# A change to a kernel

A Trainium2 kernel in raw Bass. Each change is traced through the code before it is run; then its result is given, and at the end why.

## The inputs

From the reference program:

~~~python
D_MODEL = 1024
BATCH = 1
SEQ = 512
DEPTH = 2
N_A_LAYERS = DEPTH // 2
N_B_LAYERS = DEPTH - N_A_LAYERS
CHUNK = 128
GMLP_WIDTH = 2 * D_MODEL
GMLP_GROUPS = 16
GMLP_GROUP_DIM = GMLP_WIDTH // GMLP_GROUPS
N_HEADS = 16
HEAD_DIM = D_MODEL // N_HEADS
Q_BLOCK = 128
FFN_HIDDEN = -(-8 * D_MODEL // (3 * 256)) * 256
EPS = 1e-6
DEPTH_2 = 1
D_PLE = 256
M_HEADS = 4
M_QK = 128
M_V = 256
M_WIDTH = M_HEADS * M_V
M_CHUNK = 64
CONV_W = 4
A_HEADS = 8
A_DH = 64
A_WIDTH = A_HEADS * A_DH
IDX_HEADS = 8
IDX_DH = 64
TOPK_MAX = 256
REL_BUCKETS = 32
REL_MAX_DIST = 128
D_MIX = M_WIDTH + A_WIDTH
PROJ_SIZES = [
    M_HEADS * M_QK,
    M_HEADS * M_QK,
    M_WIDTH,
    M_WIDTH,
    M_WIDTH,
    2 * M_HEADS,
    A_WIDTH,
    A_WIDTH,
    A_WIDTH,
    A_WIDTH,
    IDX_HEADS * IDX_DH,
    IDX_DH,
    IDX_HEADS,
]
PROJ_TOTAL = int(sum(PROJ_SIZES))
SPLIT_POINTS = [int(v) for v in np.cumsum(PROJ_SIZES)[:-1]]
_drawn_inputs = setup_inputs
def setup_inputs(seed=0):
    out = dict(first_inputs(seed))
    for name, value in second_inputs(seed + 1).items():
        if name != "x":
            out[name + "_2"] = value
    return out
def setup_inputs(seed=0):
    import zlib
    import numpy as np
    out = dict(_drawn_inputs(seed))
    spreads = {}
    factors = {'pre_mix_g': 2.991,
     'post_ffn_g': 2.735,
     'a_b_in': 8.0,
     'a_ln_g': 8.0,
     'a_ln_b': 48.082,
     'kv_ada_b': 7.92,
     'kv_norm_g': 3.852,
     'k_norm_g': 8.0,
     'b_q_norm_g': 6.575,
     'rel_bias_2': 3.218,
     'm_norm_2': 3.551}
    for name, (base, spread) in spreads.items():
        noise = np.random.default_rng([zlib.crc32(name.encode()), seed]).standard_normal(out[name].shape)
        drawn = base * np.exp(spread * noise) if base else spread * noise
        out[name] = __import__('jax').numpy.asarray(drawn.astype(out[name].dtype))
    for name, factor in factors.items():
        out[name] = (out[name] * factor).astype(out[name].dtype)
    return out
~~~

## The kernel

This version passes the check below. Parts that the changes do not touch are left out, as marked.

~~~python
from contextlib import ExitStack
import numpy as np
import concourse.bass as bass
from concourse import mybir
from concourse.alu_op_type import AluOpType as ALU
F32 = mybir.dt.float32
F32R = mybir.dt.float32r
ACT = mybir.ActivationFunctionType
ds = bass.ds
P = 128
T = 512
NB = T // P
# ... lines 13 to 28 left out
KU = 4
RING = 4
REL_BUCKETS, REL_MAX_DIST = 32, 128
ADA_UNITS = ((0, 0), (0, 1), (2, 0), (2, 1), (1, 0), (1, 1), (3, 0), (3, 1))
ADA_HALF = 512
# ... lines 34 to 53 left out
class Stage:
    def __init__(self, name, iters, kchunks, reader, token_major=False, second=None, wide=False):
        self.name, self.iters, self.reader, self.token_major, self.wide = name, iters, reader, token_major, wide
        ku = KU // 2 if wide else KU
# ... lines 58 to 84 left out
def build_program(nc, io):
    S = number_stages()
    ctx = ExitStack()
    with ctx:
        def sem(name):
            return ctx.enter_context(nc.semaphore(name))
        base = 16512
        cursor = [base]
        def place(name, shape, dt=F32, at=None):
            size = int(np.prod(shape[1:])) * 4
            if at is None:
                at = cursor[0]
                cursor[0] += (size + 31) // 32 * 32
            return nc.alloc_sbuf_tensor_at(name, shape, dt, offset=at)
        K = 1024
        ring_at = cursor[0]
        raw = place("raw", [P, RING, KU, COLS])
        w_lo = place("w_lo", [P, RING, KU, COLS], F32R, at=ring_at)
        w_hi = place("w_hi", [P, RING, KU, COLS], F32R)
# ... lines 104 to 110 left out
        ones = place("ones", [P, P])
# ... lines 112 to 122 left out
        c_act = place("c_act", [P, 8])
# ... lines 124 to 129 left out
        stats = place("stats", [P, NB, 8, 6])
        m_stat = place("m_stat", [P, 5, MH, NB], at=stat_at)
        moments = place("moments", [P, NB, 2])
        sq_at = cursor[0]
        sq = place("sq", [P, 2, T])
        sq_lo = place("sq_lo", [P, 2, T], F32R, at=sq_at)
        sq_hi = place("sq_hi", [P, 2, T], F32R, at=cursor[0])
        ada_wide = place("ada_wide", [P, ADA_WIDE], at=cursor[0])
        inv_diag = place("inv_diag", [P, NB, P])
        gate_row = place("gate_row", [P, T])
        tmp = place("tmp", [P, 4, T])
        iw = place("iw", [P, NB, IH])
        mt = place("mt", [P, 2, NB, MH])
        kvbf = place("kvbf", [16, 1])
        bgate = place("bgate", [MH, 2])
        rel = place("rel", [REL_BUCKETS, AH])
        best = place("best", [P, 8])
        spacer = place("spacer", [P, 8])
        negmax = place("negmax", [P, 2, NB])
        rowsum = place("rowsum", [P, 2, NB])
        rowinv = place("rowinv", [P, 2, NB])
        sel = place("sel", [MH, MH, P])
        ph = cursor[0]
        room = 229344 - ph
        assert room >= 98 * K, room
        ada_raw = place("ada_raw", [P, 2, ADA_WIDE], at=ph + 88 * K)
        u = place("u", [P, GC, T], at=ph)
        y_hi = place("y_hi", [P, GC, T], F32R, at=ph)
        v = place("v", [P, NB, GW], at=ph + 32 * K)
# ... lines 159 to 164 stand in the diff
        ws_t = place("ws_t", [P, 16, P], at=ph + 64 * K)
        b_in = place("b_in", [P, GW], at=ph + 72 * K)
        q_bias = place("q_bias", [P, 16, P], at=ph + 80 * K)
        rows = place("rows", [P, 3, P], at=ph + 80 * K)
        c_row = place("c_row", [DC, P], at=ph + 81 * K + K // 2)
        act_hi = place("act_hi", [P, FC, T], F32R, at=ph)
        act_lo = place("act_lo", [P, FC, T], F32R, at=ph + 44 * K)
        xs_down = place("xs_down", [P, NB, D], at=ph + 16 * K)
        k_fox = place("k_fox", [P, DC, T], at=ph)
        q_fox = place("q_fox", [P, DC, T], at=ph + 16 * K)
        v_fox = place("v_fox", [P, NB, D], at=ph + 32 * K)
        gate = place("gate", [P, DC, T], at=ph + 48 * K)
        fx = {
            "rb": place("fox_rb", [P, 2, T], at=ph + 64 * K), "mb": place("fox_mb", [P, 2, 1280], at=ph + 68 * K),
            "mask": place("fox_mask", [P, 1280], at=ph + 78 * K),
            "o": place("fox_o", [P, NB, D], at=h_at),
            "p": place("fox_p", [P, 2, 1280], at=h_at + 16 * K), "pT": place("fox_pT", [P, 1280], at=h_at + 26 * K),
        }
        gl_f = place("gl_f", [16, 5, T], at=ph + 83 * K)
        wf_raw = place("wf_raw", [P, DC, P], at=ph + 68 * K)
        wf_lo = place("wf_lo", [P, DC, P], F32R, at=ph + 68 * K)
        wf_hi = place("wf_hi", [P, DC, P], F32R, at=ph + 72 * K)
        og_hi = place("og_hi", [P, DC, T], F32R, at=ph)
        og_lo = place("og_lo", [P, DC, T], F32R, at=ph + 16 * K)
        xs_fox = place("xs_fox", [P, NB, D], at=ph + 48 * K)
        x_kept = place("x_kept", [P, DC, T], at=ph + 48 * K)
        mq = place("mq", [P, MH, T], at=ph)
        mk = place("mk", [P, MH, T], at=ph + 8 * K)
# ... lines 193 to 203 left out
        XW, X_IF, X_FG, X_IW = 2 * P, P, P + 32, P + 64
        xw_raw = place("xw_raw", [P, DC, XW], at=ph)
        xw_lo = place("xw_lo", [P, DC, XW], F32R, at=ph)
        xw_hi = place("xw_hi", [P, DC, XW], F32R, at=ph + 87 * K)
        xpad = place("xpad", [P, 2, 516], at=ph + 87 * K + 4608)
        m_e = place("m_e", [P, 1280], at=ph + 92 * K)
        m_s = place("m_s", [P, 2, 1280], at=h_at + 5 * K + K // 2)
        hm = place("hm", [P, NB, MH * MV], at=h_at + 16 * K)
        dx = {
            "rb": place("dsa_rb", [P, 2, T], at=gain_at), "mb": place("dsa_mb", [P, 2, 1280], at=ph + 87 * K),
            "p": place("dsa_p", [P, 2, 1280], at=ph + 16 * K), "pT": place("dsa_pT", [P, 1280], at=ph + 26 * K),
            "o": place("dsa_o", [P, NB, AH * 64], at=h_at + 8 * K), "mask": dmask,
        }
        mix_hi = place("mix_hi", [P, 12, T], F32R, at=ph)
        mix_lo = place("mix_lo", [P, 12, T], F32R, at=ph + 50 * K)
        pt_hi = place("pt_hi", [P, 2, T], F32R, at=ph + 24 * K)
        pt_lo = place("pt_lo", [P, 2, T], F32R, at=ph + 28 * K)
        row_u = place("row_u", [AH, UROW], at=ph + 92 * K)
        one_hot = place("one_hot", [REL_BUCKETS, UROW], at=ph + 44 * K)
        acc = ctx.enter_context(nc.psum_tensor("acc", [P, 2, 2, T], F32))
        ms = ctx.enter_context(nc.psum_tensor("ms", [P, T], F32))
        ada_ps = ctx.enter_context(nc.psum_tensor("ada_ps", [P, T], F32))
        aux = ctx.enter_context(nc.psum_tensor("aux", [P, 2, T], F32))
        landed = [sem(f"w_landed{s}") for s in range(RING)]
        w_split_hi = sem("w_split_hi")
        w_split = sem("w_split")
        w_used = sem("w_used")
        acc_read = {"act": sem("acc_read_act"), "dve": sem("acc_read_dve")}
# ... lines 232 to 238 stand in the diff
        par_in, ws_in, b_in_in, q_bias_in, gates_in = (sem(n) for n in (
            "par_in", "ws_in", "b_in_in", "q_bias_in", "gates_in"))
        wf_in, fox_nd_out, xw_in, one_hot_in, rel_u_out, p_landed = (sem(n) for n in (
            "wf_in", "fox_nd_out", "xw_in", "one_hot_in", "rel_u_out", "p_landed"))
        stored, consts, par_t, par_ok, c_ok, xt_ps = (sem(n) for n in (
            "stored", "consts", "par_t", "par_ok", "c_ok", "xt_ps"))
        x_ready, ada_used, ada_ready, ada_sum, ada_col, sq_ready = (sem(n) for n in (
            "x_ready", "ada_used", "ada_ready", "ada_sum", "ada_col", "sq_ready"))
        sum_ready, std_ready, t_ready, h_hi, h_ready = (sem(n) for n in (
            "sum_ready", "std_ready", "t_ready", "h_hi", "h_ready"))
        sg_ready, a_hi, act_ready, ws_masked, wst_ps, wst_ready = (sem(n) for n in (
            "sg_ready", "a_hi", "act_ready", "ws_masked", "wst_ps", "wst_ready"))
        v_added, v_gelu, ln_moments, ln_std, v_norm, r_ps = (sem(n) for n in (
            "v_added", "v_gelu", "ln_moments", "ln_std", "v_norm", "r_ps"))
        r_read, mix_ps, mix_read, hsq_ready, hs_ps, hstd = (sem(n) for n in (
            "r_read", "mix_ps", "mix_read", "hsq_ready", "hs_ps", "hstd"))
        kq_ready, sw_zero, sw_split_hi, sw_split, f_ps, f_read = (sem(n) for n in (
            "kq_ready", "sw_zero", "sw_split_hi", "sw_split", "f_ps", "f_read"))
        ls_abs, ls_log, fox_d_ready, og_ps = (sem(n) for n in (
            "ls_abs", "ls_log", "fox_d_ready", "og_ps"))
        xw_ps, xw_read, iw_ps, ix_ps, ix_relu, ix_added = (sem(n) for n in (
            "xw_ps", "xw_read", "iw_ps", "ix_ps", "ix_relu", "ix_added"))
        xpad_zero, xpad_ready, conv_ready, conv_used, u_ps = (sem(n) for n in (
            "xpad_zero", "xpad_ready", "conv_ready", "conv_used", "u_ps"))
        y_ps = sem("y_ps")
        row_u_ready, dmask_ready, mz_ready, ogate_ready, fg_ready, em_ready = (sem(n) for n in (
            "row_u_ready", "dmask_ready", "mz_ready", "ogate_ready", "fg_ready", "em_ready"))
        mt_ps, mt_ready, mk_scaled, gb_ps, gb_ready, qk_ps = (sem(n) for n in (
            "mt_ps", "mt_ready", "mk_scaled", "gb_ps", "gb_ready", "qk_ps"))
        m_e_ready, m_s_ready, num_ps, r_ready, hm_sq, hm_ready = (sem(n) for n in (
            "m_e_ready", "m_s_ready", "num_ps", "r_ready", "hm_sq", "hm_ready"))
        mix_t, p_t, bdiag_ready, gain_ps, out_ready, hm_std, hm_scaled, diag_ready, ada_first_ps, v_norm_act, ln_ready, gain_ready = (sem(n) for n in (
            "mix_t", "p_t", "bdiag_ready", "gain_ps", "out_ready", "hm_std", "hm_scaled", "diag_ready", "ada_first_ps", "v_norm_act", "ln_ready", "gain_ready"))
        for kind, a in (("fox", fx), ("dsa", dx)):
            a["rb_in"] = [sem(f"{kind}_rb_in{e}") for e in range(2)]
            for n in ("mb_ready", "s_ps", "lg_ready", "e_ready", "t_ps", "pt_act", "pt_dve", "o_ps", "o_read", "sum_read"):
                a[n] = sem(f"{kind}_{n}")
        fx.update(q=q_fox, k=k_fox, v=v_fox, pairs=NH // 2, toeplitz=False, rb_dmas=1, mb_free=None,
                  banks_free=((acc_read["act"], 2 + S["gate"].read0 + S["gate"].groups),), late_banks=(), t_banks=())
        dx.update(q=aq, k=ak, v=av, pairs=AH // 2, toeplitz=True, rb_dmas=P // REL_COPIES, mb_free=(m_s_ready, NB * MH + 1),
                  banks_free=((hm_ready, NB * (MH - 1) + 2),), late_banks=((hm_ready, NB * (MH - 1) + 3),), t_banks=((hm_ready, NB * MH + 1),))
# ... lines 280 to 348 left out
        def ada_unit_home(s):
            return ada_first[:, s] if s < 2 else ada_next[:, 5 if s == 2 else s - 3]
# ... lines 351 to 362 left out
        def load_stage(sp, name, ada=None, unroll=False, skip=0):
# ... lines 364 to 386 left out
        OUT_BANKS = [[bank(0), bank(1), bank(2), bank(3)], [aux[:, 0, :], aux[:, 1, :], ms[:], ada_ps[:]]]
        GAIN_BANKS = [(aux[:, 0, :], aux[:, 1, :])] * 2 + [(ms[:], ada_ps[:]), (aux[:, 0, :], aux[:, 1, :])]
        XB_BANKS = [(bank(0), aux[:, 0, :]), (bank(1), aux[:, 1, :]), (aux[:, 0, :], aux[:, 1, :]), (ms[:], ada_ps[:])]
        XT_BANKS = [aux[:, 0, :], aux[:, 1, :], bank(2), bank(3)]
        IX_BANKS = [aux[:, 0, :], aux[:, 1, :], ms[:], ada_ps[:]]
        IX_HOMES = [tmp[:, 0, :], tmp[:, 1, :], inv_diag[:].rearrange("p b t -> p (b t)"), gate_row[:]]
        AHEAD_BANKS = [bank(0), bank(1), bank(2), bank(3)]
        OG_BANKS = AHEAD_BANKS + [ada_ps[:], aux[:, 0, :], aux[:, 1, :], ms[:]]
        MIX_BANKS = AHEAD_BANKS + [aux[:, k % 2, :] for k in range(4, 12)]
        M_BANKS = [aux[:, 0, :], aux[:, 1, :], ada_ps[:], bank(3)]
# ... lines 397 to 402 left out
        XG_BANKS = [ms[:], ada_ps[:]]
        LAST_BANKS = [aux[:, 0, :], aux[:, 1, :], ms[:], ada_ps[:]]
# ... lines 405 to 409 left out
        S_BANKS = [[bank(0)[:, 0:P], bank(2)[:, 0:T // 2], bank(0)[:, P:T], bank(1)],
                   [bank(3)[:, 0:P], bank(2)[:, T // 2:T], bank(3)[:, P:T], ada_ps[:]]]
# ... lines 412 to 423 left out
        def attention_sp(sp, a, source, pairs=None):
# ... lines 425 to 431 left out
        def attention_pool(pool, a, part):
            def body(i):
                for e in range(2):
# ... lines 435 to 440 left out
                    for b in range(NB):
                        lo = (NB - 1 - b) * P if a["toeplitz"] else 0
                        last = pool.tensor_tensor(a["mb"][:, e, OFF[b]:OFF[b] + WIDTH[b]], a["rb"][:, e, lo:lo + WIDTH[b]],
                                                  a["mask"][:, OFF[b]:OFF[b] + WIDTH[b]], ALU.add)
# ... lines 445 to 546 left out
        def attention_dve(dve, a, ahead, chunks, beside=lambda i: None):
# ... lines 548 to 551 left out
            def soft(i, part):
                for b, e in L_PARTS[part]:
# ... lines 554 to 560 left out
                    dve.tensor_tensor_reduce(a["p"][:, e, cols], S_BANKS[e][b], a["mb"][:, e, cols], -1.0, 3e38,
                                             ALU.add, ALU.min, negmax[:, e, b:b + 1]).then_inc(a["lg_ready"], 1)
# ... lines 563 to 630 left out
        def split_hi(act, st, i, j, units=slice(None)):
            for x, (_, nk) in list(enumerate(st.units[j]))[units]:
                s = slot_of(st, i, j, x)
                act.wait_ge(landed[s], landed_value(st, i, j, x))
                part = slice(0, KU if st.wide else nk)
                act.activation(w_hi[:, s, part, :], raw[:, s, part, :], ACT.Copy).then_inc(w_split_hi, 1)
        def split_lo(eng, st, i, j, units=slice(None)):
            for x, (_, nk) in list(enumerate(st.units[j]))[units]:
                s = slot_of(st, i, j, x)
                eng.wait_ge(w_split_hi, unit_no(st, i, j, x) + 1)
                part = slice(0, KU if st.wide else nk)
# ... lines 642 to 656 left out
        def _(sp):
            sp.dma_start(c_row[:], io["c"][0].rearrange("(k p) -> k p", p=P)).then_inc(c_in, 16)
            def ada_unit(n):
                wide, half = ADA_UNITS[n]
                rows_k = ada_w[0][4 * P * half:4 * P * (half + 1), ADA_HALF * wide:ADA_HALF * (wide + 1)]
                sp.dma_start(ada_unit_home(n), rows_k.rearrange("(k p) n -> p k n", p=P)).then_inc(ada_in[n], 16)
            for b in range(NB):
                sp.dma_start(x_tok[:, b, :], io["x"][0, b * P:(b + 1) * P, :]).then_inc(x_in[b], 16)
            ada_unit(0)
            ada_unit(1)
            def rows128(a):
                return a.rearrange("(j p) -> j p", p=P)
            def par_row(dst, src):
                sp.dma_start(dst, src).then_inc(par_in, 16)
            for r, name in ((0, "pre_mix_g"), (16, "post_mix_g"), (32, "pre_ffn_g"), (48, "post_ffn_g")):
                par_row(rows[r:r + 16, 1, :], io[name].rearrange("l (j p) -> (l j) p", p=P))
            for r, a in ((64, io["kv_norm_g"]), (72, io["norm_in_2"][0]), (80, io["norm_final_2"]),
                         (88, io["a_b_in"][0, 0:GW])):
                par_row(rows[r:r + a.shape[0] // P, 1, :], rows128(a))
            for r, a in ((0, io["ada_b"][0]), (48, io["kv_ada_b"]), (64, io["ada_b"][1])):
                par_row(rows[r:r + a.shape[0] // P, 0, :], rows128(a))
            par_row(rows[0:32, 2, :], io["conv_w_2"][0].rearrange("w (j p) -> (w j) p", p=P))
            for half in range(2):
                par_row(rows[32:33, 2, half * 64:half * 64 + 64], io["k_norm_g"].rearrange("(a d) -> a d", a=1))
                par_row(rows[33:34, 2, half * 64:half * 64 + 64], io["b_q_norm_g"])
            for r, a in ((34, io["a_ln_g"][0]), (50, io["a_ln_b"][0]), (66, io["m_norm_2"][0])):
                par_row(rows[r:r + a.shape[0] // P, 2, :], rows128(a))
            ada_unit(2)
            load_unit(sp, S["mlp_v"], src_of["mlp_v"], 0, 0, 0)
            ada_unit(3)
            sp.wait_ge(ada_in[0], 16)
            ada_unit(4)
            load_unit(sp, S["mlp_v"], src_of["mlp_v"], 0, 1, 0)
            sp.wait_ge(ada_in[2], 16)
            ada_unit(5)
            ada_unit(6)
            sp.wait_ge(ada_in[3], 16)
            ada_unit(7)
            for g in range(2):
# ... lines 696 to 701 stand in the diff
                         io["a_b_s"][0].rearrange("g t -> (g t)").rearrange("(a n) -> a n", a=1).broadcast_to([P, GW])) \
                .then_inc(q_bias_in, 16)
            def par(dst, src, s):
                sp.dma_start(dst, src).then_inc(s, 16)
            par(kvbf[:], io["kv_b_f"].rearrange("(h a) -> h a", a=1), gates_in)
            for a in range(2):
                par(bgate[:, a:a + 1], io["b_gate_2"][0, a * MH:(a + 1) * MH].rearrange("(h a) -> h a", a=1), gates_in)
            par(rel[:], io["rel_bias_2"], gates_in)
            ada_slot_load(sp, 0)
            load_stage(sp, "mlp_v", skip=2, unroll=True)
            load_stage(sp, "mlp_u", unroll=True)
            def load_out(name, slots):
                st = S[name]
                for g in range(2):
                    for x in range(len(st.units[g])):
                        load_unit(sp, st, src_of[name], 0, g, x)
                        if (g, x) in slots:
                            ada_slot_load(sp, slots[g, x])
            load_out("mlp_out", {(0, 4): 16, (0, 6): 17, (1, 0): 18, (1, 2): 19})
            def gu0_ada(i, j):
                if 2 * i + j:
                    ada_slot_load(sp, 19 + 2 * i + j)
            load_stage(sp, "gu0", gu0_ada, unroll=True)
            ada_slot_load(sp, 19 + S["gu0"].groups)
            load_out("down0", {(0, 4 + n): 42 + n for n in range(6)})
            load_stage(sp, "k")
            sp.wait_ge(sw_zero, 1)
            sp.dma_start(wf_raw[:, :, 0:NH], io["kv_w"][:, 2 * D:2 * D + NH].rearrange("(k p) n -> p k n", p=P)).then_inc(wf_in, 16)
            for name in ("v", "q"):
                load_stage(sp, name)
# ... lines 732 to 778 left out
        def _(act):
            act.nop().then_inc(acc_read["act"], 2)
            act.wait_ge(c_ps, 1)
            act.activation(head_ones_r[:], head_ones[:], ACT.Copy)
            act.activation(c_act[:], aux[:, 0, 0:DC], ACT.Silu).then_inc(c_ok, 1)
# ... lines 784 to 873 left out
            def keep_chunk(k):
                act.wait_ge(xt_ps, k + 1)
                act.activation(x_first[:, k, :], XT_BANKS[k % len(XT_BANKS)], ACT.Copy).then_inc(kept_ready, 1)
            for k in range(KU):
                keep_chunk(k)
            split_hi(act, S["mlp_v"], 0, 0, slice(0, 1))
            for k in range(KU):
                keep_chunk(KU + k)
# ... lines 882 to 886 left out
            hi_chunks("h0", KU, hh, KU)
# ... lines 888 to 956 left out
            def v_epilogue(st, i, j):
                if (i, j) == (1, 1):
                    log_sigmoid(gl_f[:, 1, :], 1)
                    hi_chunks("h2", KU, hh, free=lambda k: S["q"].unit0 - 1 + RING)
# ... lines 961 to 964 left out
            hi_chunks("h2", DC - KU, hh, KU, free=lambda k: S["q"].unit0 + RING)
# ... lines 966 to 993 left out
            def ixq_epilogue(st, i, j):
                scaled_epilogue(ixq, 64.0 ** -0.5)(st, i, j)
                if j == 0:
                    act.wait_ge(xw_in, 16 * 5)
                    for k in (0, KU):
                        act.activation(xw_hi[:, k:k + KU, :], xw_raw[:, k:k + KU, :], ACT.Copy).then_inc(sw_split_hi, 1)
# ... lines 1000 to 1124 left out
        def _(pool):
# ... lines 1126 to 1128 left out
            pool.memset(ones[:], 1.0)
# ... lines 1130 to 1183 left out
            lo_chunks("h0", KU, hh, hl, KU)
# ... lines 1185 to 1238 left out
            def split_xw(st, i, j):
                if j == 0:
                    for n, k in enumerate((0, KU)):
                        pool.wait_ge(sw_split_hi, 2 + n)
                        pool.tensor_tensor(xw_lo[:, k:k + KU, :], xw_raw[:, k:k + KU, :], xw_hi[:, k:k + KU, :].bitcast(F32),
# ... lines 1244 to 1268 left out
        def _(pe):
            pe.nop().then_inc(w_used, RING)
            def products(out, pairs, first, last, check=False):
                for n, (w, x) in enumerate(pairs):
                    ins = pe.matmul(out, w, x, start=first and n == 0, stop=last and n == len(pairs) - 1, skip_group_check=check)
                return ins
            def gemm(name, hi, lo, ready, ready0, after=None, unroll=False, second=None, before_chunk=None, n=None, iters=None, start=0):
                st = S[name]
                before = STAGES[STAGES.index(st) - 1] if st.group0 else None
                def body(i):
                    for j in range(2):
# ... lines 1280 to 1284 left out
                        for x, (k0, nk) in enumerate(st.units[j]):
                            s = slot_of(st, i, j, x)
                            pe.wait_ge(w_split, unit_no(st, i, j, x) + 1)
                            for kk in range(nk):
                                k = k0 + kk
# ... lines 1290 to 1292 left out
                                if st.token_major:
                                    for b in range(NB):
                                        blk = slice(b * P, (b + 1) * P)
                                        wh, wl = w_hi[:, s, kk, :], w_lo[:, s, kk, :]
                                        ins = products(sums_tok(j)[:, b, :], ((a_hi[:, k, blk], wh), (a_hi[:, k, blk], wl), (a_lo[:, k, blk], wh)),
                                                       k == 0 and b % 2 == 0, k == kc - 1, True)
                                else:
                                    for m in range(2):
                                        col = slice(m * P, (m + 1) * P)
                                        wh, wl = w_hi[:, s, kk, col], w_lo[:, s, kk, col]
# ... lines 1303 to 1319 left out
            def first_pair(st, before, hi, lo, ready, ready0, after, before_chunk, n):
                for half in range(2):
                    tokens = slice(2 * P * half, 2 * P * (half + 1))
                    for j in range(2):
# ... lines 1324 to 1328 left out
                        for x, (k0, nk) in enumerate(st.units[j]):
# ... lines 1330 to 1332 left out
                            for kk in range(nk):
                                k = k0 + kk
                                if half and before_chunk:
                                    before_chunk(0, j, k)
                                for m in range(2):
                                    col = slice(m * P, (m + 1) * P)
                                    wh, wl = w_hi[:, s, kk, col], w_lo[:, s, kk, col]
# ... lines 1340 to 1348 left out
            def gemm_out(n, name, hi, lo, ready, ready0, before_chunk=None, free=(), apart=False):
# ... lines 1350 to 1352 left out
                def multiply(g, x, kk, b):
                    s, k = slot_of(st, 0, g, x), units[x][0] + kk
                    wh, wl = wide_slot(w_hi, s)[:, kk, :], wide_slot(w_lo, s)[:, kk, :]
                    return products(OUT_BANKS[g][b], ((hi(k, b), wh), (hi(k, b), wl), (lo(k, b), wh)), k == 0, k == kc - 1)
                def inputs(g, x, kk):
                    k = units[x][0] + kk
                    if kk == 0:
# ... lines 1360 to 1370 left out
                for x in range(len(units)):
# ... lines 1372 to 1379 left out
                    else:
                        for kk in range(2):
                            inputs(0, x, kk)
                            for b in range(NB):
                                ins = multiply(0, x, kk, b)
# ... lines 1385 to 1389 left out
                for x in range(head):
                    for kk in range(2):
                        inputs(1, x, kk)
                        for b in range(NB):
                            ins = multiply(1, x, kk, b)
                    ins.then_inc(w_used, 1)
                entered = set()
                def block_unit(b, x):
                    for kk in range(2):
                        if x not in entered:
                            inputs(1, x, kk)
                        ins = multiply(1, x, kk, b)
                    entered.add(x)
# ... lines 1403 to 1408 left out
                block_unit(1, c3).then_inc(y_ps, 1)
                block_unit(2, c0)
                block_unit(3, c0).then_inc(w_used, 1)
                block_unit(2, c1)
                x_block(n, 0, XS[n])
                block_unit(3, c1).then_inc(w_used, 1)
                block_unit(2, c2)
                x_block(n, 1, XS[n])
                block_unit(2, c3).then_inc(y_ps, 1)
                block_unit(3, c2).then_inc(w_used, 1)
                block_unit(3, c3).then_inc(w_used, 1)
            def wide_columns(q):
                pe.wait_ge(ada_ready, q + 1)
                if q:
                    pe.wait_ge(ada_col, q)
                for m in range(ADA_WIDE // P):
                    ins = pe.matmul(ada_ps[:, m:m + 1], ada_wide[:, m * P:(m + 1) * P], ones[:, 0:1], start=True, stop=True)
                ins.then_inc(ada_sum, 1)
            def wide_beside(slot0):
                def before_chunk(i, j, k):
                    slot = slot0 + 2 * i + j
                    if k == 2 and slot % 4 == 0 and slot:
                        wide_columns(slot // 4 - 1)
                return before_chunk
            def unit_columns(n):
                wide, half = ADA_UNITS[n]
                out = (ms if n < 4 else ada_ps)
                pe.wait_ge(ada_in[n], 16)
                for k in range(KU):
# ... lines 1438 to 1446 stand in the diff
                    ins = pe.matmul(GAIN_BANKS[n][half], ones[:], gain_row[:, half * T:(half + 1) * T], start=True, stop=True)
                ins.then_inc(gain_ps, 1)
            def first_to_features(k0, k1):
                for k in range(k0, k1):
                    if k >= len(XT_BANKS):
                        pe.wait_ge(kept_ready, k - len(XT_BANKS) + 1)
                    for b in range(NB):
                        ins = pe.matmul(XT_BANKS[k % len(XT_BANKS)][:, b * P:(b + 1) * P], x_tok[:, b, k * P:(k + 1) * P], inv_diag[:, b, :],
                                        start=True, stop=True)
                    ins.then_inc(xt_ps, 1)
            pe.wait_ge(consts, 1)
            pe.wait_ge(c_in, 16)
            pe.transpose(aux[:, 0, 0:DC], c_row[:], ident[0:DC, 0:DC]).then_inc(c_ps, 1)
            pe.wait_ge(c_ok, 1)
            unit_columns(0)
            pe.wait_ge(diag_ready, 1)
            first_to_features(0, 2)
            pe.wait_ge(par_in, 16 * 19)
            for n, r in enumerate((112, 104, 74)):
                pe.transpose(bank(1 + n)[:, 0:r], rows[0:r, n, :], ident[0:r, 0:r]).then_inc(par_t, 1)
            unit_columns(1)
            pe.wait_ge(par_ok, 3)
            first_to_features(2, 4)
            unit_columns(2)
            unit_columns(3)
            first_to_features(KU, DC)
            WS_BANKS = [aux[:, 0, :], aux[:, 1, :], ms[:], ada_ps[:]]
            R_BANKS = [aux[:, 0, :], aux[:, 1, :], ms[:], aux[:, 0, :]]
            def row_sums(q):
                pe.matmul(R_BANKS[q], ones[:], ws_t[:, 4 * q:4 * q + 4, :].rearrange("p g t -> p (g t)"), start=True, stop=True).then_inc(r_ps, 1)
            def token_weights(i, j, k):
                if (i, j, k) == (0, 1, 4):
                    pe.wait_ge(ws_masked, 1)
                    for q in range(4):
                        for n in range(4):
                            ins = pe.transpose(WS_BANKS[q][:, n * P:(n + 1) * P], ws_raw[:, 4 * q + n, :], ident[:])
                        ins.then_inc(wst_ps, 1)
                if (i, j, k) == (1, 1, 4):
                    pe.wait_ge(wst_ready, 4)
                    for q in range(3):
                        row_sums(q)
                if (i, j, k) == (2, 1, 4):
                    pe.wait_ge(r_read, 1)
                    row_sums(3)
                if (i, j, k) == (3, 1, 4):
                    pe.wait_ge(r_read, 4)
                    spread_gain(0)
                wide_beside(0)(i, j, k)
            def first_unit(j, x, n, used):
                st = S["mlp_v"]
                s, (k0, nk) = slot_of(st, 0, j, x), st.units[j][x]
# ... lines 1498 to 1509 stand in the diff
                    pe.wait_ge(h_ready, CH["h0"] + k + 1)
                    wh, wl = w_hi[:, s, kk, :], w_lo[:, s, kk, :]
                    for b in range(NB):
                        ins = products(sums_tok(j)[:, b, :], ((hh[:, k, tokens_of(b)], wh), (hh[:, k, tokens_of(b)], wl), (hl[:, k, tokens_of(b)], wh)),
                                       k == 0 and b % 2 == 0, k == DC - 1, True)
                if used:
                    ins.then_inc(w_used, used)
            for j in range(2):
                pe.wait_ge(acc_read["dve"], S["mlp_v"].read0 + j + 1)
            first_unit(0, 0, 0, 1)
            pe.wait_ge(kept_ready, DC)
            first_unit(1, 0, 1, 0)
            first_unit(0, 1, 2, 2)
            first_unit(1, 1, 3, 1)
            gemm("mlp_v", hh, hl, h_ready, CH["h0"], unroll=True, before_chunk=token_weights, start=1)
            def mix_tokens(g):
                if g % V_PART == 0:
                    pe.wait_ge(v_norm, NB // 2 * (g // V_PART + 1))
                    pe.wait_ge(v_norm_act, NB // 2 * (g // V_PART + 1))
                if g == 0:
                    pe.wait_ge(gain_ready, 1)
                if g >= 2:
                    pe.wait_ge(mix_read, g - 1)
                for b in range(NB):
                    ins = pe.matmul(aux[:, g % 2, b * P:(b + 1) * P], v[:, b, g * P:(g + 1) * P], ws_t[:, g, :], start=True, stop=True)
                ins.then_inc(mix_ps, 1)
            def mixing_in_u(i, j, k):
                g = 2 * i + j
# ... lines 1538 to 1614 left out
            for n in range(2):
                for k in range(DC):
                    if n == 0 and k % KU == 0:
                        pe.wait_ge(sw_split, 2 + k // KU)
# ... lines 1619 to 1657 left out
            def gate_columns(i, j, k):
                if (i, j) == (1, 0):
# ... lines 1660 to 1664 left out
                    ins = pe.matmul(ada_ps[:, k * MH:(k + 1) * MH], src[:, b * P:(b + 1) * P], ident[0:MH, 0:MH], start=True, stop=True)
# ... lines 1666 to 1739 left out
            def last_block(b):
                st = S["ple"]
                for x, (k0, nk) in enumerate(st.units[0]):
                    s = slot_of(st, st.iters - 1, 0, x)
                    pe.wait_ge(w_split, unit_no(st, st.iters - 1, 0, x) + 1)
                    for kk in range(nk):
                        k = k0 + kk
                        wh, wl = w_hi[:, s, kk, :], w_lo[:, s, kk, :]
# ... lines 1748 to 1759 left out
                                       k == 0 and b % 2 == 0, k == st.kchunks[1] - 1, True)
                ins.then_inc(last_second, 1)
            last_block(0)
            last_block(1)
            last_seconds()
            last_block(2)
            last_block(3)
        @block.vector
        def _(dve):
            dve.nop().then_inc(acc_read["dve"], 2)
            dve.nop().then_inc(ada_used, 2)
            def ada_chunk(n):
                q, k = divmod(n, DC)
                if k == 0 and q:
                    wide_finish(q - 1)
                dve.wait_ge(ada_landed[n % 2], 16 * (n // 2 + 1))
                if k == 0:
                    dve.tensor_scalar(ada_wide[:], ada_raw[:, n % 2, :], c_act[:, 0:1], None, ALU.mult).then_inc(ada_used, 1)
                else:
                    dve.drain()
                    dve.scalar_tensor_tensor(ada_wide[:], ada_raw[:, n % 2, :], c_act[:, k:k + 1], ada_wide[:], ALU.mult, ALU.add) \
                        .then_inc(ada_used, 1)
                if k == DC - 1:
                    dve.drain().then_inc(ada_ready, 1)
            def ada_slot(slot):
                ada_chunk(2 * slot)
                ada_chunk(2 * slot + 1)
            def wide_finish(q):
# ... lines 1788 to 1793 stand in the diff
                dve.drain()
            def free_tmp(c):
                if c >= 4:
                    dve.wait_ge(h_ready, c - 3)
            def modulation(gain, scale):
                dve.scalar_tensor_tensor(scol[:], scale, 1.0, gain, ALU.add, ALU.mult)
                dve.drain()
            def normed(name, col, shift=None, keep=False, kept=None, kept_sem=None, k0=0, k1=DC):
                for k in range(k0, k1):
                    c = CH[name] + k
                    free_tmp(c)
                    if kept is not None:
                        src = kept[:, k, :]
                        if kept_sem is not None:
                            dve.wait_ge(kept_sem, k + 1)
                    else:
                        src = XT_BANKS[k % len(XT_BANKS)]
                        dve.wait_ge(xt_ps, XT[name] + k + 1)
                    if keep:
                        dve.tensor_copy(x_kept[:, k, :], src)
                    dve.tensor_scalar(tmp[:, c % 4, :], src, col[:, k:k + 1], shift[:, k:k + 1] if shift is not None else None,
                                      ALU.mult, ALU.add if shift is not None else ALU.bypass).then_inc(t_ready, 1)
            def gain_diagonal(gain, gate_col):
                dve.tensor_tensor(bcol[:], gate_col, gain, ALU.mult)
                dve.drain()
                dve.tensor_tensor(gain_row[:].rearrange("p (k n) -> p k n", k=DC), ident[:].unsqueeze(1).broadcast_to([P, DC, P]),
                                  bcol[:].unsqueeze(2).broadcast_to([P, DC, P]), ALU.mult).then_inc(bdiag_ready, 1)
            def gain_copy(n):
                dve.wait_ge(gain_ps, n + 1)
# ... lines 1823 to 1825 left out
            def add_square_sums(n, g):
                dve.wait_ge(sq_ready, 8 * n + 2 * g + 2)
                if g:
                    ins = dve.tensor_tensor(square_sum[:, 4, :], square_sum[:, 0 if g == 1 else 4, :], square_sum[:, g, :], ALU.add)
# ... lines 1830 to 1833 left out
            def first_products(n):
# ... lines 1835 to 1837 left out
                dve.tensor_scalar(square_sum[:, 2, :], square_sum[:, 0, :], 1.0 / D, EPS, ALU.mult, ALU.add).then_inc(sum_ready, 1)
            def output_tail(n, name, following, dst, col, shift=None, keep=False):
# ... lines 1840 to 1843 left out
                def update(b):
# ... lines 1845 to 1850 left out
                    for g in range(2):
                        part = x_tok[:, b, g * T:(g + 1) * T]
                        ins = dve.scalar_tensor_tensor(part, OUT_BANKS[g][b], r, part, ALU.mult, ALU.add)
# ... lines 1854 to 1866 left out
                def features(b, k0=0, k1=4):
# ... lines 1868 to 1875 left out
                    for k in range(k0, k1):
                        ins = dve.tensor_scalar(feature_home(b, c, 0)[:, k * P:(k + 1) * P], src[:, k * P:(k + 1) * P], col[:, k:k + 1],
                                                shift[:, k:k + 1] if shift is not None else None,
                                                ALU.mult, ALU.add if shift is not None else ALU.bypass)
# ... lines 1880 to 1894 left out
                scale(1)
                if keep:
                    features(0, first)
                split_first(S[following])
                features(1)
                low_part(1)
                update(2)
                update(3)
                scale(2)
                invert()
                features(2)
                features(3)
                low_part(2)
                low_part(3)
            def setup_modulation(half):
                k0, k1 = KU * half, KU * (half + 1)
                dve.wait_ge(ada_first_ps, half + 1)
                for c in (0, DC):
                    dve.tensor_tensor(mod[:, c + k0:c + k1], (ada_ps if half else ms)[:, c + k0:c + k1], par_a[:, c + k0:c + k1], ALU.add)
                dve.drain()
                dve.scalar_tensor_tensor(scol[:, k0:k1], mod[:, DC + k0:DC + k1], 1.0, par_b[:, k0:k1], ALU.add, ALU.mult)
                dve.drain()
                normed("h0", scol[:], mod[:, 0:8], kept=x_first, kept_sem=kept_ready, k0=k0, k1=k1)
            inverse_deviation(0)
            dve.tensor_tensor(inv_diag[:], ident[:].unsqueeze(1).broadcast_to([P, NB, P]),
                              small[:, 4:8].unsqueeze(2).broadcast_to([P, NB, P]), ALU.mult).then_inc(diag_ready, 1)
            for n, (dst, r) in enumerate(((par_a, 112), (par_b, 104), (par_c, 74))):
                dve.wait_ge(par_t, n + 1)
                dve.tensor_copy(dst[:, 0:r], bank(1 + n)[:, 0:r]).then_inc(par_ok, 1)
# ... lines 1924 to 1929 stand in the diff
                for g in range(st.groups):
                    epilogue(st, g // 2, g % 2)
            def weights_copies(q):
                dve.wait_ge(wst_ps, q + 1)
                dve.tensor_copy(ws_t[:, 4 * q:4 * q + 4, :].rearrange("p g t -> p (g t)"), (aux[:, 0, :], aux[:, 1, :], ms[:], ada_ps[:])[q]) \
                    .then_inc(wst_ready, 1)
            def token_bias(q):
                dve.wait_ge(r_ps, q + 1)
                src = (aux[:, 0, :], aux[:, 1, :], ms[:], aux[:, 0, :])[q]
                for n in range(4):
                    g = 4 * q + n
                    ins = dve.scalar_tensor_tensor(q_bias[:, g, :], src[:, n * P:(n + 1) * P], par_c[:, 50 + g:51 + g],
                                                   q_bias[:, g, :], ALU.mult, ALU.add)
                ins.then_inc(r_read, 1)
            def v_epilogue(st, i, j):
                if (i, j) == (0, 0):
                    dve.wait_ge(b_in_in, 16)
                if i or j:
                    ada_slot(2 * i + j)
                if (i, j) == (3, 1):
                    gain_copy(0)
                wait_sums(dve, st, i, j)
                c = COLS * (2 * i + j)
                dve.tensor_tensor(v[:, :, c:c + COLS], sums_tok(j), b_in[:, c:c + COLS].unsqueeze(1).broadcast_to([P, NB, COLS]),
                                  ALU.add).then_inc(acc_read["dve"], 1)
                dve.drain().then_inc(v_added, 1)
                if not (i or j):
                    ada_slot(0)
                dve.wait_ge(v_gelu, 2 * i + j + 1)
# ... lines 1959 to 1984 left out
            def mixed_pair(p):
                for g in (2 * p, 2 * p + 1):
# ... lines 1987 to 1989 left out
                    dve.scalar_tensor_tensor(tmp[:, c % 4, :].rearrange("p (b t) -> p b t", b=NB), aux[:, g % 2, :].rearrange("p (b t) -> p b t", b=NB),
                                             par_c[:, 34 + g:35 + g], q_bias[:, g:g + 1, :].broadcast_to([P, NB, P]),
                                             ALU.mult, ALU.add).then_inc(mix_read, 1)
# ... lines 1993 to 2040 left out
            def log_forget(f, ab, low, total, n):
# ... lines 2042 to 2048 left out
                dve.tensor_tensor_scan(total, ones[0:rows_n, 0:1].broadcast_to([rows_n, T]), low, 0.0, ALU.mult, ALU.add)
# ... lines 2050 to 2052 left out
            dve.tensor_scalar(gl_f[:, 0, :], aux[0:NH, 0, :], kvbf[:], None, ALU.add).then_inc(f_read, 1)
# ... lines 2054 to 2090 left out
            def add_head(n):
# ... lines 2092 to 2096 left out
                else:
                    dve.drain()
                    dve.scalar_tensor_tensor(part, IX_HOMES[n % 4][:, 0:WIDTH[b]], iw[:, b, h:h + 1], part, ALU.mult, ALU.add).then_inc(ix_added, 1)
            def convolve(t):
# ... lines 2101 to 2106 left out
                for w in range(1, 4):
                    dve.drain()
                    ins = dve.scalar_tensor_tensor(out, xpad[:, m, w:w + T], par_c[:, 8 * w + t:8 * w + t + 1], out, ALU.mult, ALU.add)
# ... lines 2110 to 2120 left out
            for b in range(1, NB):
                diag = score[:, OFF[b] - P + b * P:OFF[b] - P + (b + 1) * P]
                dve.tensor_tensor(diag, diag, tri[:], ALU.add)
            dve.drain()
            for b in range(1, NB):
# ... lines 2126 to 2138 left out
                dve.tensor_scalar(sel_part, sel_part, -NEG, NEG, ALU.mult, ALU.add)
# ... lines 2140 to 2143 left out
            dve.tensor_scalar(sq[0:MH, 0, :], sq[0:MH, 0, :], bgate[:, 0:1], None, ALU.add)
            dve.tensor_scalar(sq[0:MH, 1, :], sq[0:MH, 1, :], bgate[:, 1:2], None, ALU.add)
# ... lines 2146 to 2151 left out
            dve.tensor_tensor(gate_row[0:MH, :], run_max, sq[0:MH, 1, :], ALU.add).then_inc(fg_ready, 1)
            dve.nop().then_inc(gb_ready, 1)
            dve.wait_ge(mt_ps, 1)
            dve.tensor_copy(mt[:].rearrange("p n b h -> p (n b h)"), ada_ps[:, 0:2 * NB * MH]).then_inc(mt_ready, 1)
            dve.drain()
            def head_decays(h):
# ... lines 2158 to 2161 left out
                dve.tensor_tensor(tmp[:, 1, :].rearrange("p (b t) -> p b t", b=NB), tmp[:, 0, :].rearrange("p (b t) -> p b t", b=NB),
                                  tri_t[:].unsqueeze(1).broadcast_to([P, NB, P]), ALU.add).then_inc(gb_ready, 1)
# ... lines 2164 to 2219 left out
            for g in range(st.groups):
                wait_sums(dve, st, g // 2, g % 2)
                part = x_tok[:, :, g * COLS:(g + 1) * COLS]
                dve.tensor_tensor(part, part, sums_tok(g % 2), ALU.add).then_inc(acc_read["dve"], 1)
# ... lines 2224 to 2233 left out
            for i in range(st.iters - 1):
# ... lines 2235 to 2241 left out
                dve.tensor_tensor(part, part, tmp[:, 2:4, :].rearrange("p a (b n) -> p (a b) n", b=2), ALU.add).then_inc(x_ready, 1)
                add_square_sums(4, i)
            dve.drain()
            dve.tensor_scalar(square_sum[:, 0, :], square_sum[:, 4, :], 1.0 / D, EPS, ALU.mult, ALU.add).then_inc(sum_ready, 1)
            def last_update(b):
# ... lines 2247 to 2251 left out
                dve.tensor_tensor(part, part, tmp[:, 2 + b // 2, at], ALU.add).then_inc(x_ready, 1)
# ... lines 2253 to 2284 left out
~~~

## The check

Each version is built for the chip and then run in the instruction-level simulator with its race detector on. The run must end, and the outputs must be finite and agree with the reference within bounds. A version can fail by a data race, a semaphore race, a deadlock, NaN or inf, wrong values, a read of memory that it has not written, or a refusal by the build. The simulator fills memory that was never written with NaN and refuses most reads of bytes that still belong to an earlier tile.

## Change 1, to the kernel above

~~~diff
--- before.py
+++ after.py
@@ -159,6 +159,7 @@
         y_lo = place("y_lo", [P, NB, GW], F32R, at=ph + 32 * K)
         ada_first = place("ada_first", [P, 2, KU, ADA_HALF], at=ph)
         ada_next = place("ada_next", [P, len(ADA_UNITS) - 2, KU, ADA_HALF], at=ph + 32 * K)
+        ada_setup = place("ada_setup", [P, ADA_HALF], at=ph + 82 * K)
         x_first = place("x_first", [P, DC, T], at=ph + 16 * K)
         ws_raw = place("ws_raw", [P, 16, P], at=ph)
         xs_mlp = place("xs_mlp", [P, NB, D], at=ph)
@@ -232,7 +233,7 @@
         ada_in = [sem(f"ada_in{s}") for s in range(len(ADA_UNITS))]
         x_in = [sem(f"x_in{b}") for b in range(NB)]
         ada_landed = [sem("ada_landed0"), sem("ada_landed1")]
-        c_in, c_ps, kept_ready = sem("c_in"), sem("c_ps"), sem("kept_ready")
+        c_in, c_ps, kept_ready, ada_setup_ready = sem("c_in"), sem("c_ps"), sem("kept_ready"), sem("ada_setup_ready")
         last_gate, last_second = sem("last_gate"), sem("last_second")
         hsq_split = sem("hsq_split")
         xstd_ready, xinv_ready, xn_dve, xn_act = (sem(n) for n in ("xstd_ready", "xinv_ready", "xn_dve", "xn_act"))
@@ -696,6 +697,7 @@
                 load_unit(sp, S["mlp_v"], src_of["mlp_v"], 0, g, 1)
             sp.wait_ge(par_t, 3)
             sp.wait_ge(ada_first_ps, 1)
+            sp.wait_ge(ada_setup_ready, 1)
             sp.dma_start(ws_raw[:], io["a_w_s"][0].rearrange("g t s -> t g s")).then_inc(ws_in, 16)
             sp.dma_start(b_in[:], io["a_b_in"][0:1, GW:2 * GW].broadcast_to([P, GW])).then_inc(b_in_in, 16)
             sp.dma_start(q_bias[:].rearrange("p g t -> p (g t)"),
@@ -1438,9 +1440,13 @@
                     for m in range(4):
                         ins = pe.matmul(out[:, 4 * wide + m:4 * wide + m + 1], ada_unit_home(n)[:, k, m * P:(m + 1) * P],
                                         c_act[:, KU * half + k:KU * half + k + 1],
-                                        start=n % 4 == 0 and k == 0 and m == 0, stop=half == 1 and k == KU - 1, skip_group_check=True)
+                                        start=n in (0, 6) and k == 0 and m == 0, stop=half == 1 and k == KU - 1, skip_group_check=True)
                 if n % 4 == 3:
                     ins.then_inc(ada_first_ps, 1)
+            def setup_sums():
+                pe.wait_ge(ada_setup_ready, 1)
+                for m in range(4):
+                    pe.matmul(ada_ps[:, 4 + m:5 + m], ada_setup[:, m * P:(m + 1) * P], ones[:, 0:1], start=False, stop=True, skip_group_check=True)
             def spread_gain(n):
                 pe.wait_ge(bdiag_ready, n + 1)
                 for half in range(2):
@@ -1498,12 +1504,10 @@
                 pe.wait_ge(w_split, n + 1)
                 for kk in range(nk):
                     k = k0 + kk
-                    if (j, k) == (0, 2):
-                        unit_columns(4)
-                    if (j, k) == (1, 0):
-                        unit_columns(5)
+                    if (j, k) == (1, 1):
                         unit_columns(6)
-                    if (j, k) == (1, 1):
+                    if (j, k) == (1, 2):
+                        setup_sums()
                         unit_columns(7)
                     if k >= KU:
                         token_weights(0, j, k)
@@ -1788,6 +1792,18 @@
                 dve.wait_ge(ada_sum, q + 1)
                 cols = slice(2 * ADA_SETUP + DC * q, 2 * ADA_SETUP + DC * (q + 1))
                 dve.tensor_tensor(mod[:, cols], ada_ps[:, 0:DC], par_a[:, cols], ALU.add).then_inc(ada_col, 1)
+            def ada_unit(n):
+                half = ADA_UNITS[n][1]
+                dve.wait_ge(ada_in[n], 16)
+                for kk in range(KU):
+                    k = KU * half + kk
+                    if k == 0:
+                        dve.tensor_scalar(ada_setup[:], ada_unit_home(n)[:, kk, :], c_act[:, k:k + 1], None, ALU.mult)
+                    else:
+                        dve.scalar_tensor_tensor(ada_setup[:], ada_unit_home(n)[:, kk, :], c_act[:, k:k + 1], ada_setup[:], ALU.mult, ALU.add)
+                    ins = dve.drain()
+                if half:
+                    ins.then_inc(ada_setup_ready, 1)
             def inverse_deviation(n):
                 dve.wait_ge(std_ready, n + 1)
                 dve.reciprocal(small[:, 4:8], small[:, 0:NB])
@@ -1924,6 +1940,8 @@
             dve.drain()
             dve.wait_ge(c_ok, 1)
             setup_modulation(0)
+            ada_unit(4)
+            ada_unit(5)
             setup_modulation(1)
             def each_group(name, epilogue):
                 st = S[name]
~~~

### Trace

**Step 1. Hunks in order.**
- Hunk 1 adds `ada_setup`, [P, 512] F32, at `ph + 82 * K`.
- Hunk 2 adds the semaphore `ada_setup_ready`.
- Hunk 3 adds `sp.wait_ge(ada_setup_ready, 1)` ahead of the loads of `ws_raw`, `b_in` and `q_bias`.
- Hunk 4 moves the start flag of `unit_columns` from n in (0, 4) to n in (0, 6), and adds `setup_sums`, four matmuls of `ada_setup` into `ada_ps[:, 4:8]` with `start=False`.
- Hunk 5 removes the PE calls for units 4 and 5, puts unit 6 at (1, 1), and puts `setup_sums` and unit 7 at (1, 2).
- Hunk 6 adds the vector engine's `ada_unit`, which accumulates units 4 and 5 into `ada_setup` and increments `ada_setup_ready`.
- Hunk 7 calls it for 4 and 5 between the two `setup_modulation` calls.

**Step 2. Arithmetic of the columns.** `ADA_UNITS[4]` is (1, 0) and `ADA_UNITS[5]` is (1, 1). These units formerly gave columns 4 to 7, since the output index was `4 * wide + m`. Now, on partition p, `ada_setup[p, n]` is the sum over k = 0..7 of `w[k, p, n] * c_act[p, k]`. A matmul with `ones[:, 0:1]` sums over p. Columns 4+m, m = 0..3, come out with the same 1024-term sum. `setup_modulation(1)` reads `ada_ps[:, 4:8]` and `[:, 12:16]`, so setup sums and units 6 and 7 fill exactly those.

**Step 3. Are the written-bits right with `start=False`?** Unit 6 issues its first matmul with start at k = 0, m = 0, which clears the bits of the whole `ada_ps` bank. The Trainium skill (PSUM page) says that a matmul without that flag overwrites where the bit is clear and adds where it is set. Unit 6 sets only columns 12 to 15. `setup_sums`, later on the same in-order queue, meets clear bits at 4 to 7 and overwrites. Unit 7 adds to 12 to 15. `token_weights`, which also writes `ada_ps`, runs in `first_unit` only for `k >= KU`, after this. In `ms`, n = 0 still starts the bank and n = 2 adds its columns 8 to 11. The values stand.

**Step 4. The DVE chain.** Unit 4 has half 0: kk = 0 gives k = 0, a plain `tensor_scalar`, so `ada_setup` is first written and not read. k = 1, 2, 3 accumulate, each behind a `dve.drain()`. Unit 5 has k = 4..7, and its final drain carries `then_inc(ada_setup_ready, 1)`, so the value is 1 exactly once. `c_act` was waited for by `dve.wait_ge(c_ok, 1)` before. `ada_in[4]` and `ada_in[5]` are waited to 16. Operands are all SBUF F32 [P, 512] with a [P, 1] scalar, the same form `ada_chunk` uses. The homes of units 4 and 5 are `ada_next` indices 1 and 2, i.e. 40 K to 56 K past `ph`. `v` covers them, but its DVE write comes later on the same engine, behind the `dve.drain()` of each step.

**Step 5. Can it deadlock?** The PE at (1, 2) waits for `ada_setup_ready`. The DVE reaches that after `setup_modulation(0)`, which needs `ada_first_ps` 1 (from unit 3, earlier on PE) and `kept_ready` from ACT. The units 4 and 5 are issued by SP before the new SP wait, behind waits only on `ada_in[0]` and `ada_in[2]`, apart from any in the body of `load_unit`. The DVE then waits for `ada_first_ps` 2, incremented by unit 7, which depends on `ada_setup_ready` already given. The first weight units for both j are loaded before the new wait too. No cycle is visible here.

**Step 6. Who else owns the bytes of `ada_setup`?** It covers 82 K to 84 K past `ph`. `rows` takes 80 K to 81.5 K and `c_row` 81.5 K to 82 K, so neither is touched. `q_bias` is [P, 16, 128] F32, 8 KiB per partition at 80 K, so 80 K to 88 K: `ada_setup` lies wholly inside it, at groups 4 to 7. The new SP wait was evidently placed for this overlap.

**Step 7. Does that wait cover both accesses of `ada_setup`?** The accesses before the `q_bias` load are the DVE writes (and its own rereads) and the PE reads in `setup_sums`. SP's list is `par_t` 3, `ada_first_ps` 1, `ada_setup_ready` 1. Value 1 of `ada_setup_ready` says the DVE has finished. The PE's `setup_sums` is released by that same increment: `pe.wait_ge(ada_setup_ready, 1)`. So the PE read and the SP DMA are both successors of the one event, with nothing between them.

Could `ada_first_ps` order them? Its value 1 comes from `unit_columns(3)` (n % 4 == 3), which PE issues well before `setup_sums`. The increment following `setup_sums` is the second, from unit 7, and SP asks only for 1. `par_t` is earlier still. Between the new wait and the `q_bias` DMA stand just the `ws_raw` and `b_in` DMAs, which carry no wait. Those lines are all printed.

Could the earlier DMAs on SP delay it safely? The Trainium skill (DMA page) gives the completion semaphore as the ordering an author has; queue position does not bind a DMA to PE. The `q_bias` DMA writes all of 80 K to 88 K on 128 partitions while the PE may still be reading `ada_setup[:, m * P:(m + 1) * P]` as its stationary operand. This is an unordered write after read.

**Step 8. How late is the PE read?** Before (1, 2) the PE must have `kept_ready` 8 and `h_ready` for k up to 1, then run the whole of `first_unit(0, 0)`, k = 0 and 1 of j = 1, and unit 6, which waits on `ada_in[6]`. The SP needs only the DVE's increment. A late PE would even read bias values and give wrong columns; an early one would read correctly, with the pair still unordered.

**Step 9. The other overlaps of that load.** `ws_raw` at 0 to 8 K covers unit 0's home and `b_in` at 72 K to 80 K covers unit 2's home (`ada_next` index 5). Both are read by the PE before `ada_first_ps` 1, which SP waits for. These close.

**Step 10. Weighing.** The column sums, the bits, the DVE chain and the waits for progress hold. One fault remains: SP's `q_bias` DMA against the PE's read of `ada_setup`, released by the same semaphore value with no ordering between them, on every schedule. Wrong values are only a possible consequence of timing, so the race should be reported first. The forecast is a data race.

Verdict before the run: it fails with a data race (chance of passing: 4 in 100).

### Result

The version failed with a data race.

~~~text
RaceCondition: Single-core race (core 0)
READ(ada_setup_103) without proper synchronization with prior op WRITE(q_bias_109) that updates q_bias_in to 16, but this READ only waited on q_bias_in >= 0. The prior op is SDMA packets on HWDGE queue of SP (qSPDynamicHW) engines 0,1,2,3,4,5,6,7,8,9,10,11,12,13,14,15 (#38 on engine 0).
Prior Instruction I-215 :  SP DMACopy out=[dt.float32@q_bias_109_set:[[2048, 128], [1, 2048]]] in=[dt.float32@in_a_b_s_set:[[0, 128], [1, 2048]]] queue=qSPDynamicHW mode=Copy oob_is_err=True cce_op=AluOpType.bypass single_packet=False ant_dge_precooked=True  update:S[q_bias_in]+=16
Current Instruction I-4184 :  PE Matmult wait:S[ada_setup_ready]>=1 out=[dt.float32@ada_ps_set+4:[[512, 128], [1, 1]]] in=[dt.float32@ones_58_set:[[128, 128], [1, 1]], dt.float32@ada_setup_103_set:[[512, 128], [1, 128]]] start_tensor_calc=False stop_tensor_calc=True tile_size=(128, 128) tile_position=(0, 0) 
~~~

## Trying a fix

Step 7 found this fault. The message's prior write is I-215, SP's `q_bias` DMA, and its unordered read is I-4184, the PE matmul on `ada_setup`. A repair needs SP to wait for that read: `ada_first_ps` 2 follows it, and only `q_bias` needs the wait.

~~~diff
--- before.py
+++ after.py
@@ -698,7 +698,7 @@
             sp.wait_ge(par_t, 3)
             sp.wait_ge(ada_first_ps, 1)
-            sp.wait_ge(ada_setup_ready, 1)
             sp.dma_start(ws_raw[:], io["a_w_s"][0].rearrange("g t s -> t g s")).then_inc(ws_in, 16)
             sp.dma_start(b_in[:], io["a_b_in"][0:1, GW:2 * GW].broadcast_to([P, GW])).then_inc(b_in_in, 16)
+            sp.wait_ge(ada_first_ps, 2)
             sp.dma_start(q_bias[:].rearrange("p g t -> p (g t)"),
                          io["a_b_s"][0].rearrange("g t -> (g t)").rearrange("(a n) -> a n", a=1).broadcast_to([P, GW])) \
~~~

Unit 7's last matmul raises `ada_first_ps` to 2 after `setup_sums` on the same queue, and `setup_sums` follows the DVE's writes, so the load follows every access of `ada_setup`. The new risk is a deadlock, since SP now stops before its later loads. Unit 7 needs only the `ada_unit` loads and first weight units issued earlier, while `ws_raw` and `b_in` still go out before the wait. Left-out waits on `q_bias_in` are the remaining doubt. Chance of passing: 88 in 100.

The patched version passed the check.

The run confirms that `ada_first_ps` 2 orders the load, that the later stop of SP ends in no deadlock, and that no second fault shows; the patched version was not run on a chip. It cures the fault. `q_bias` and every load that SP issues after it now also wait for unit 7. The forecast's "needs only" is too narrow: the PE also waited on `c_in` and `par_in`, and it read `x_tok`; SP issued those loads earlier too.

## Why change 1 failed

Deciding rule, from the code and the message: a load over reused bytes must be ordered, directly or through a chain of waits, after every earlier access to them, the readers as well as the writer. The Trainium skill's TensorE page says that matmuls complete in program order, so an increment on a later matmul stands for that reader.

A chip could be harmed: the DMA can replace the sums with bias values before the PE reads them, giving wrong columns 4 to 7 (not run).

In the original kernel `ada_setup` did not exist; `rows` and `c_row` under `q_bias` were protected by `par_t` 3.

The trace in hindsight. Step 7 decided it, on the overlap that step 6 supplied; both recount.

Step 8 is false in "`h_ready` for k up to 1": finishing `first_unit(0, 0)` already needs later chunks, at least k = 2 by the removed `(0, 2)` branch, and k = 3 if the unit holds `KU` chunks.

Step 5's "waits only on `ada_in[0]` and `ada_in[2]`" rests on the unprinted body of `load_unit`. The message settles that doubt for the two new waits on `ada_setup_ready`, since both I-215 and I-4184 came to run. The pass of the patched version settles the sums and written-bits of steps 2 and 3, within the simulator. The message settles for its run which came first, left open in step 8: the DMA write.

To carry over. When a DMA reloads bytes that a new scratch tile borrows, check that the DMA is ordered after every access of the scratch, its reads included; a semaphore value that only releases a reader does not show that the reader has finished.
